# A change to a kernel

A Trainium2 kernel in raw Bass. Each change is traced through the code before it is run; then its result is given, and at the end why.

## The inputs

From the reference program:

~~~python
D_MODEL = 1024
BATCH = 1
SEQ = 256
DEPTH = 2
HEAD_DIM = 64
MIX_WIDTH = D_MODEL
DIFF_WIDTH = MIX_WIDTH // 2
DIFF_HEADS = DIFF_WIDTH // (2 * HEAD_DIM)
SWA_WIDTH = MIX_WIDTH - DIFF_WIDTH
SWA_Q_HEADS = SWA_WIDTH // HEAD_DIM
SWA_KV_HEADS = 2
SWA_GROUP = SWA_Q_HEADS // SWA_KV_HEADS
WINDOW = 128
BLOCK = 128
D_FF = ((8 * D_MODEL // 3 + 127) // 128) * 128
ROPE_THETA = 10000.0
ALPHA = (2.0 * DEPTH) ** 0.25
BETA = (8.0 * DEPTH) ** -0.25
LN_EPS = 1e-5
RMS_EPS = 1e-5
DQ = DIFF_HEADS * 2 * HEAD_DIM
DK = DIFF_HEADS * 2 * HEAD_DIM
DV = DIFF_HEADS * 2 * HEAD_DIM
SQ = SWA_Q_HEADS * HEAD_DIM
SK = SWA_KV_HEADS * HEAD_DIM
SV = SWA_KV_HEADS * HEAD_DIM
IN_COLS = DQ + DK + DV + SQ + SK + SV
CHUNK = 64
D_A = D_MODEL // 2
S5_H = 16
S5_G = D_A // S5_H
S5_P = 64
DT_MIN = 1e-3
DT_MAX = 1e-1
D_B = D_MODEL - D_A
POOL_WINDOWS = (2, 4, 8, 16)
POOL_GROUPS = len(POOL_WINDOWS)
POOL_C = D_B // POOL_GROUPS
SB_HEADS = 16
SB_HEAD_DIM = D_MODEL // SB_HEADS
TOP_K = 2
def setup_inputs(seed=0):
    out = dict(first_inputs(seed))
    for name, value in second_inputs(seed + 1).items():
        if name != "x":
            out[name + "_2"] = value
    return out
def setup_inputs(seed=0):
    import zlib
    import numpy as np
    out = dict(_drawn_inputs(seed))
    spreads = {}
    factors = {'swa_sink': 8.0,
     's5_lambda_re_2': 8.0,
     's5_b_im_2': 2.894,
     's5_c_re_2': 2.69,
     's5_c_im_2': 3.368,
     'ln_ffn_g_2': 3.963}
    for name, (base, spread) in spreads.items():
        noise = np.random.default_rng([zlib.crc32(name.encode()), seed]).standard_normal(out[name].shape)
        drawn = base * np.exp(spread * noise) if base else spread * noise
        out[name] = jnp.asarray(drawn.astype(out[name].dtype))
    for name, factor in factors.items():
        out[name] = (out[name] * factor).astype(out[name].dtype)
    return out
~~~

## The kernel

This version passes the check below. Parts that the changes do not touch are left out, as marked.

~~~python
import math
from contextlib import ExitStack, contextmanager
import numpy as np
import concourse.bass as bass
from concourse import mybir
ALU = mybir.AluOpType
ACT = mybir.ActivationFunctionType
F32 = mybir.dt.float32
F32R = mybir.dt.float32r
I32 = mybir.dt.int32
AX_X = mybir.AxisListType.X
P = 128
T = 256
TT = T // P
# ... lines 15 to 17 left out
D_FF = ((8 * D // 3 + 127) // 128) * 128
HALF = 256
FF_STEPS = D_FF // HALF
UNIT = 2048
RAW = 6
SPLIT = 3
AHEAD = 2
ALPHA = (2.0 * DEPTH) ** 0.25
LN_EPS = 1e-5
RMS_EPS = 1e-5
HD = 64
SCALE = HD ** -0.5
FAR = -1e30
DIFF_HEADS = 4
SWA_Q = 8
WINDOW = 128
N_EXPERTS = 16
D_EXPERT = 512
# ... lines 36 to 41 stand in the diff
S5_TILES = G5 * P5 // P
POOL_WINDOWS = (2, 4, 8, 16)
SLOTS = P
ELSEWHERE = 4096.0
TWO_PI = 2.0 * math.pi
PI_IN = 3.1415925
ROUND = 1.5 * 2.0 ** 23
TP_HI = 6.28125
TP_MID = float(np.float32(TWO_PI - TP_HI) * 1.0)
TP_MID = math.floor((TWO_PI - TP_HI) * 2.0 ** 21) / 2.0 ** 21
TP_LO = TWO_PI - TP_HI - TP_MID
GELU_C = 2.0 * math.sqrt(2.0 / math.pi)
# ... lines 54 to 66 left out
        before = dict(self.n)
# ... lines 68 to 81 left out
class FeedForward(Gated):
    def __init__(self, w_in, w_out):
        v = w_in.rearrange("(u k p) (g j c) -> g u j p k c", p=P, u=2, g=2, c=HALF)
        super().__init__(v[0], v[1], w_out.rearrange("(j k p) c -> j p k c", p=P, k=2), FF_STEPS, 2)
# ... lines 86 to 97 left out
class Experts(Gated):
    def __init__(self, w1, w3, w2):
        ins = [w.rearrange("e (u k p) (j c) -> u j e p k c", p=P, u=2, c=HALF) for w in (w1, w3)]
        super().__init__(*ins, w2.rearrange("e (j k p) c -> j e p k c", p=P, k=2), MOE_STEPS, 1)
        self.experts = True
    def pick(self, v, i, j):
        e, half = i + j // EXPERT_STEPS, j % EXPERT_STEPS
        if isinstance(e, int):
            return v[half, e]
        return v[half, bass.ds(e, 1)].rearrange("o p k c -> (o p) k c")
# ... lines 108 to 111 left out
def program(nc, a, out):
    with ExitStack() as ctx:
# ... lines 114 to 119 left out
        raw = [sb(f"raw{i}", [P, UNIT]) for i in range(RAW)]
        hi = [sb(f"w_hi{i}", [P, UNIT], F32R) for i in range(SPLIT)]
        lo = [sb(f"w_lo{i}", [P, UNIT], F32R) for i in range(SPLIT)]
        x = sb("x_rows", [P, TT, D])
# ... lines 124 to 131 left out
        stats = sb("stats", [P, TT, 2, 6])
# ... lines 133 to 145 left out
        before = sb("before", [P, N_EXPERTS, N_EXPERTS])
# ... lines 147 to 151 left out
        y_bank = [[bank(f"y{t}{c}") for c in range(2)] for t in range(TT)]
        h_bank = [bank(f"h{t}") for t in range(TT)]
        turn_bank = [bank(f"turn{t}") for t in range(TT)]
        unit_loaded = [sem(f"unit_loaded{i}") for i in range(RAW)]
        hi_ready = sem("hi_ready")
        lo_ready = sem("lo_ready")
# ... lines 158 to 163 left out
        y_half = sem("y_half")
# ... lines 165 to 176 left out
        dve_link = sem("dve_link")
# ... lines 178 to 246 left out
        def _(sp):
            seen = Tally(sp)
            n = [0]
            def load(*pieces):
                s = n[0] % RAW
                if n[0] >= RAW:
                    sp.wait_ge(lo_ready, seen(lo_ready))
                k = pieces[0].shape[1]
                dst = raw[s][:, :].rearrange("p (k c) -> p k c", k=k)
# ... lines 256 to 259 left out
            def load_gated(w):
# ... lines 261 to 267 left out
                with seen.loop(w.rounds, [(lo_ready, 6)]) as i:
# ... lines 269 to 295 left out
            s = n[0] % RAW
            sp.wait_ge(lo_ready, seen(lo_ready))
            sp.dma_start(raw[s][:, 0:P], a["p_2"][0, 0, 0:P, 0:P]).then_inc(unit_loaded[s], 32)
# ... lines 299 to 394 left out
        def _(pool):
# ... lines 396 to 425 left out
            pool.memset(minus_half[:, :], -0.5).then_inc(const_made, 1)
            pool.memset(half_pi[:, :], math.pi / 2).then_inc(const_made, 1)
            pool.memset(swa_mask[:, :, :], 0.0).then_inc(pool_link, 1)
            pool.memset(causal[:, :], 0.0).then_inc(pool_link, 1)
            pool.memset(before[:, :, :], 1.0).then_inc(pool_link, 1)
            pool.wait_ge(pool_link, seen(pool_link, 3))
            pool.affine_select(out=swa_mask[:, 0, :], in_=swa_mask[:, 0, :], compare_op=ALU.is_ge, fill=FAR,
                               base=WINDOW, pattern=[[-1, T]], channel_multiplier=1).then_inc(const_made, 1)
            pool.affine_select(out=swa_mask[:, 1, :], in_=swa_mask[:, 1, :], compare_op=ALU.is_ge, fill=FAR,
                               base=WINDOW - P, pattern=[[1, T]], channel_multiplier=-1).then_inc(const_made, 1)
            pool.affine_select(out=causal[:, P:T], in_=causal[:, P:T], compare_op=ALU.is_gt, fill=FAR, base=0,
                               pattern=[[-1, P]], channel_multiplier=1).then_inc(const_made, 1)
# ... lines 438 to 444 stand in the diff
                    link(pool.tensor_scalar(rstd[:, t], moments[:, t, 1:2], eps, None, ALU.add))
                    pool.tensor_tensor(rstd[:, t], rstd[:, t], minus_half[:, 0:1], ALU.pow).then_inc(rstd_ready, 1)
            def next_ln(g, b):
# ... lines 448 to 460 stand in the diff
                    link(pool.affine_select(out=tri_ones[:, 0:P], in_=tri_ones[:, 0:P], compare_op=ALU.is_ge, fill=0.0,
                                            base=0, pattern=[[1, P]], channel_multiplier=-1))
                    pool.affine_select(out=tri_ones[:, 0:P], in_=tri_ones[:, 0:P], compare_op=ALU.not_equal,
                                       fill=-ELSEWHERE, base=0, pattern=[[-1, P]], channel_multiplier=1)\
                        .then_inc(const_made, 1)
                    for i, n in enumerate(("re", "im")):
# ... lines 467 to 473 stand in the diff
                else:
                    next_ln(a["ln_mix_g_2"][0], a["ln_mix_b_2"][0])
            def load_p(l):
                load(h[:, :, :], a["p_2"][l, 0].rearrange("(t p) c -> p t c", p=P), p_loaded)
            load_p(0)
            for i in range(S5_TILES):
                q, b = i % 4, i % 2
                pool.wait_ge(scan_ready, seen(scan_ready))
                if i >= 2:
                    pool.wait_ge(y_part, seen(y_part))
# ... lines 484 to 496 stand in the diff
        def mm3(pe, dst, left, right, start, stop):
            pe.matmul(dst, left[0], right[0], start=start, stop=False)
            pe.matmul(dst, left[0], right[1], start=False, stop=False)
            return pe.matmul(dst, left[1], right[0], start=False, stop=stop)
        @block.tensor
        def _(pe):
            seen = Tally(pe)
            n = [0]
            def unit(k):
                s = n[0] % SPLIT
                n[0] += 1
                pe.wait_ge(lo_ready, seen(lo_ready))
                return [w[s][:, :].rearrange("p (k c) -> p k c", k=k) for w in (hi, lo)]
            def xt_part(k, t):
                return xt_hi[:, k, t * P:(t + 1) * P], xt_lo[:, k, t * P:(t + 1) * P]
            def tile(banks, parts=2, half=None, late=None):
                if late is not None:
                    w = []
                    for t in range(TT):
                        if t == 1:
                            pe.wait_ge(xt_lo_ready, seen(xt_lo_ready, 2))
                        for u in range(2):
                            if t == 0 and u == 1:
                                late()
                            if t == 0:
                                w.append(unit(4))
                            for k in range(4):
                                mm = mm3(pe, banks[t][:, :], xt_part(4 * u + k, t), (w[u][0][:, k], w[u][1][:, k]),
                                         u == 0 and k == 0, u == 1 and k == 3)
                            if t == 1:
                                mm.then_inc(unit_used, 1)
                        if t == 0 and half is not None:
                            mm.then_inc(half, 1)
                    return
                for u in range(parts):
                    w = unit(KD // parts)
                    width = UNIT // (KD // parts)
                    for t in range(TT):
                        for k in range(KD // parts):
                            mm = mm3(pe, banks[t][:, 0:width], xt_part(u * (KD // parts) + k, t), (w[0][:, k], w[1][:, k]),
                                     u == 0 and k == 0, u == parts - 1 and k == KD // parts - 1)
                        if t == 0 and u == parts - 1 and half is not None:
# ... lines 539 to 545 stand in the diff
                    pe.wait_ge(p_loaded, seen(p_loaded, 16))
                else:
                    pe.wait_ge(h_ready, seen(h_ready, TT))
                for k in range(2):
                    for t in range(TT):
                        mm = pe.transpose(turn_bank[0][:, k * T + t * P:k * T + (t + 1) * P], h[:, t, k * P:(k + 1) * P],
                                          ident[:, :])
                mm.then_inc(h_turned, 1)
            def down(first, last):
                w = unit(2)
                pe.wait_ge(ht_lo_ready, seen(ht_lo_ready))
                for t in range(TT):
                    for c in range(2):
                        for k in range(2):
# ... lines 560 to 567 stand in the diff
                    tile(h_bank, half=half, late=late if j == 0 else None)
                    if j > 0:
                        down(j == 1, False)
                    turn_h()
                for j in range(w.peeled + 1):
                    step(j)
                with seen.loop(w.rounds, [(lo_ready, 6), (h_ready, 2 * TT), (ht_lo_ready, 2)]):
                    step(w.peeled + 1)
                    step(w.peeled + 2)
                n[0] += 6 * (w.rounds - 1)
                down(False, True)
            def turn_to_xt(src, ready, also=None):
                def turn(t):
                    if also is not None:
                        pe.wait_ge(also, seen(also))
                    for b in range(2):
                        if ready is x_ready or ready is not None and b == 0:
# ... lines 585 to 611 left out
            def hybrid(l, late):
                for j in range(5):
                    if j >= 2:
                        pe.wait_ge(tile_taken, seen(tile_taken, TT))
                    tile([y_bank[t][j % 2] for t in range(TT)], parts=1 if j == 3 else 2, late=late if j == 0 else None)
# ... lines 617 to 635 left out
                def pv(i):
                    pe.wait_ge(pt_ready, seen(pt_ready))
                    t = i % 2
                    for c in range(1 if i < 8 else 2):
                        if i < 8:
                            dst = y_bank[t][0][:, (i // 2) * P:(i // 2 + 1) * P]
                            cols = slice((i // 2) * P, (i // 2 + 1) * P)
                        else:
                            head = 2 * ((i - 8) // 2) + c
                            dst = y_bank[t][1][:, head * HD:(head + 1) * HD]
# ... lines 646 to 653 left out
                matrix(late=turn_to_xt(mix, mix_ready, swa_out))
            def stick_breaking(late):
                for j in range(6):
                    tile([y_bank[t][j % 2] for t in range(TT)], late=late if j == 0 else None)
# ... lines 658 to 661 left out
                banks = [y_bank[t][c] for t in range(TT) for c in range(2)]
# ... lines 663 to 692 left out
            def s5_and_pool(late):
                tile([y_bank[t][0] for t in range(TT)], late=late)
# ... lines 695 to 707 left out
                tile([y_bank[t][1] for t in range(TT)])
# ... lines 709 to 712 left out
                for g in range(4):
                    for k in range(TT):
                        mm = pe.matmul(y_bank[1][g // 2][:, (g % 2) * T:(g % 2 + 1) * T],
# ... lines 716 to 726 left out
                def outputs(i):
# ... lines 728 to 731 left out
                    for at, (left, right) in enumerate(terms):
                        mm = pe.matmul(y_bank[c // 2][c % 2][32 * q:32 * q + 32, 0:T],
# ... lines 734 to 757 left out
            def before_experts(late):
                pe.wait_ge(rw_lo_ready, 1)
                for t in range(TT):
                    if t == 1:
                        late()
# ... lines 763 to 767 left out
                for j in range(2):
                    tile([y_bank[t][j] for t in range(TT)])
# ... lines 770 to 790 left out
            def gathered_experts(l):
# ... lines 792 to 816 left out
                    for c in range(2):
                        for k in range(2):
                            mm = mm3(pe, z[c][:, :], (ht_hi[:, k, 0:SLOTS], ht_lo[:, k, 0:SLOTS]),
                                     [v[:, k, c * 512:(c + 1) * 512] for v in w], first and k == 0, not first and k == 1)
                    mm.then_inc(done, 1)
                def scatter(b, first, last):
                    pe.wait_ge(ye_lo_ready[l], seen(ye_lo_ready[l], 2))
                    if first:
                        pe.wait_ge(tile_taken, seen(tile_taken, TT))
                    for t in range(TT):
                        for c in range(2):
                            for part in range(2):
# ... lines 829 to 836 stand in the diff
                    gate_up(pair, b, 0)
                    pe.wait_ge(turn_taken[l], seen(turn_taken[l]))
                    k = 4 * b + 2 * s
                    if next_:
                        if k == 0:
                            pe.wait_ge(slots_ready[l], seen(slots_ready[l]))
                        gather(k, 1 - pair, turn)
                    gate_up(pair, b, 1)
                    if next_:
                        pe.wait_ge(xe_ready[l], seen(xe_ready[l]))
                        gather(k + 1, 1 - pair, turn)
                    if s == 1:
# ... lines 849 to 879 left out
                with seen.loop(SLOT_ROUNDS, [(lo_ready, 24), (h_ready, 8 * TT), (ht_lo_ready, 8), (slots_ready[l], 2),
# ... lines 881 to 891 left out
            late = turn_to_xt(x, None)
            for l in range(DEPTH):
                gated(ff[l][0], late=late)
                hybrid(l, turn_to_xt(x, x_ready))
                gated(ff[l][1], late=turn_to_xt(x, x_ready))
                late = turn_to_xt(x, x_ready)
            for l in range(DEPTH):
                (s5_and_pool, stick_breaking)[l](late)
                before_experts(turn_to_xt(x, x_ready))
                experts(l)
                if l < DEPTH - 1:
                    late = turn_to_xt(x, x_ready)
        @block.scalar
        def _(act):
# ... lines 906 to 914 left out
            def split(times=1):
                times, early[0] = times - early[0], 0
                for _ in range(times):
                    s, r = n[0] % SPLIT, n[0] % RAW
                    act.wait_ge(unit_loaded[r], seen(unit_loaded[r], 32))
                    if n[0] >= SPLIT:
                        act.wait_ge(unit_used, seen(unit_used))
                    act.activation(hi[s][:, :], raw[r][:, :], ACT.Copy).then_inc(hi_ready, 1)
                    n[0] += 1
            def wait_units():
                act.wait_ge(unit_used, n[0] - AHEAD)
            def gated(w, half=first_half, aside=()):
                def silu(t):
                    act.activation(gate_act[:, t], h_bank[t][:, 0:HALF], ACT.Silu).then_inc(gate_ready, 1)
                def step(j):
                    split(1 if j == 0 else 2)
                    act.wait_ge(half, seen(half))
# ... lines 932 to 942 left out
                with seen.loop(w.rounds, [(s, 32) for s in unit_loaded] + [(unit_used, 6), (half, 2), (h_turned, 2)]):
# ... lines 944 to 946 left out
                if w is not moe[-1]:
# ... lines 948 to 982 left out
            def hybrid(l):
# ... lines 984 to 1000 left out
                for i in range(18):
# ... lines 1002 to 1005 left out
                    if i in (11, 12):
# ... lines 1007 to 1009 left out
                        for d in range(DIFF_HEADS):
                            ins = act.activation(rot[:, t, d * P:(d + 1) * P], y_bank[t][0][:, d * P:(d + 1) * P],
# ... lines 1012 to 1014 left out
                for t in range(TT):
                    act.activation(mix[:, t, 512:D], y_bank[t][1][:, :], ACT.Copy).then_inc(swa_out, 1)
                turned_to_xt(after_norm=False)
                split(4)
            def stick_breaking():
# ... lines 1020 to 1052 left out
                for b in range(4):
                    act.activation(xt_hi[:, 2 * b:2 * b + 2, :],
                                   y_bank[b // 2][b % 2][:, :].rearrange("p (k t) -> p k t", k=2), ACT.Copy)\
# ... lines 1056 to 1066 left out
            def s5_and_pool():
# ... lines 1068 to 1089 left out
                for b in range(2):
                    act.activation(ab_t[:, 4 + 2 * b:6 + 2 * b, :], y_bank[1][b][:, :].rearrange("p (g t) -> p g t", g=2),
# ... lines 1092 to 1125 left out
            def before_experts(l):
# ... lines 1127 to 1131 left out
                for j in range(2):
                    split(2)
                    wait_units()
                    for t in range(TT):
                        act.activation(ple_gate[:, t, j * 512:(j + 1) * 512], y_bank[t][j][:, :], ACT.Sigmoid)\
# ... lines 1137 to 1211 left out
                act.preload_act_table(ACT.Sigmoid)
                turned_to_xt()
                before_experts(l)
                experts(l)
                if l < DEPTH - 1:
                    act.preload_act_table_set("natural_log_exp_and_others")
                    turned_to_xt()
        @block.vector
        def _(dve):
            seen = Tally(dve)
            n = [0]
            def link(ins):
                ins.then_inc(dve_link, 1)
# ... lines 1225 to 1230 stand in the diff
                times, early[0] = times - early[0], 0
                for _ in range(times):
                    s, r = n[0] % SPLIT, n[0] % RAW
                    dve.wait_ge(hi_ready, seen(hi_ready))
# ... lines 1235 to 1240 stand in the diff
                dve.wait_ge(ht_hi_ready, seen(ht_hi_ready))
                dve.tensor_tensor(ht_lo[:, :, :].rearrange("p k t -> p (k t)"), turn_bank[0][:, :],
                                  ht_hi[:, :, :].bitcast(F32).rearrange("p k t -> p (k t)"), ALU.subtract)\
                    .then_inc(ht_lo_ready, 1)
            def gated(w, aside=()):
                def step(i, j):
                    split(1 if j == 0 else 2)
                    for t in range(TT):
                        dve.wait_ge(gate_ready, seen(gate_ready))
                        up = h_bank[t][:, HALF:2 * HALF]
                        if w.experts:
                            e = i + j // EXPERT_STEPS
                            g = gates[:, t, e:e + 1] if isinstance(e, int) else gates[:, t, bass.ds(e, 1)]
                            ins = dve.scalar_tensor_tensor(out=h[:, t], in0=up, scalar=g, in1=gate_act[:, t],
                                                           op0=ALU.mult, op1=ALU.mult)
                        else:
                            ins = dve.tensor_tensor(h[:, t], up, gate_act[:, t], ALU.mult)
                        ins.then_inc(h_ready, 1)
                    split()
                    low_h()
                for j in range(w.peeled + 1):
                    step(0, j)
                    if 0 < j <= len(aside):
                        aside[j - 1]()
                with seen.loop(w.rounds, [(hi_ready, 6), (gate_ready, 2 * TT), (ht_hi_ready, 2)]) as i:
                    step(i, w.peeled + 1)
# ... lines 1267 to 1282 stand in the diff
                    link(dve.scalar_tensor_tensor(out=x[:, t, :], in0=x[:, t, :], scalar=moments[:, t, 0:1],
                                                  in1=ln_gb[:, 0, :], op0=ALU.subtract, op1=ALU.mult))
                    dve.wait_ge(rstd_ready, seen(rstd_ready))
                    for c in range(2):
# ... lines 1287 to 1304 stand in the diff
                scaled(1)
                if done is x_ready:
                    split_early()
                    low_xt(1)
            def low_xt(t):
                for b in range(2):
                    dve.wait_ge(xt_hi_ready, seen(xt_hi_ready))
                    at = (slice(None), slice(4 * b, 4 * b + 4), slice(t * P, (t + 1) * P))
                    dve.tensor_tensor(xt_lo[at], turn_bank[b][:, :].rearrange("p (k t) -> p k t", k=4),
                                      xt_hi[at].bitcast(F32), ALU.subtract).then_inc(xt_lo_ready, 1)
            def reduce_angle(dst, src, whole):
                link(dve.tensor_scalar(whole, src, 1.0 / TWO_PI, ROUND, ALU.mult, ALU.add))
                link(dve.tensor_scalar(whole, whole, ROUND, None, ALU.subtract))
# ... lines 1318 to 1320 left out
            def make_lambda():
# ... lines 1322 to 1328 left out
                for l in range(DEPTH):
                    link(dve.tensor_tensor(lam[:, l:l + 1], lam_e[:, l, 0:1], lam_e[:, l, 1:2], ALU.subtract))
# ... lines 1331 to 1346 left out
            def rotate(t, src, heads, dsts, done):
# ... lines 1348 to 1351 left out
                dve.tensor_tensor(by_sin[:, :, 0:32], src[:, :, 32:64], sin[:, :, 0:32], ALU.mult).then_inc(dve_link, 1)
                dve.tensor_tensor(by_sin[:, :, 32:64], src[:, :, 0:32], sin[:, :, 32:64], ALU.mult).then_inc(dve_link, 1)
                dve.tensor_tensor(by_cos, src, cos, ALU.mult).then_inc(tile_taken, 1)
                dve.wait_ge(dve_link, seen(dve_link, 2))
# ... lines 1356 to 1359 left out
                if done is dve_link:
                    dve.wait_ge(dve_link, seen(dve_link))
            def hybrid(l):
                for j in range(5):
                    split(1 if j == 3 else 2)
                    wait_units()
                    for t in range(TT):
                        bank_ = y_bank[t][j % 2]
                        if j < 3:
                            rotate(t, bank_[:, :].rearrange("p (h d) -> p h d", h=8), 8,
                                   [qk[:, t, j * 512:(j + 1) * 512].rearrange("p (h d) -> p h d", h=8)], dve_link)
# ... lines 1371 to 1397 left out
                def probs(i):
# ... lines 1399 to 1402 left out
                    if i < 8:
                        link(dve.reciprocal(inv[:, b], sums[:, b]))
                        link(dve.tensor_scalar(p1[:, b, 1], e1[:, b, 1], inv[:, b, 1:2], lam[:, l:l + 1], ALU.mult, ALU.mult))
                        dve.scalar_tensor_tensor(out=p1[:, b, 0], in0=e1[:, b, 0], scalar=inv[:, b, 0:1], in1=p1[:, b, 1],
                                                 op0=ALU.mult, op1=ALU.subtract).then_inc(prob_ready, 1)
# ... lines 1408 to 1413 left out
                for i in range(17):
                    if i < 16:
                        maxima(i)
                    if i >= 1:
                        probs(i - 1)
                    if i in (14, 15):
                        if i == 14:
                            dve.wait_ge(sub_rstd, seen(sub_rstd))
                        t = i - 14
                        for d in range(DIFF_HEADS):
                            at = slice(d * P, (d + 1) * P)
                            ins = dve.scalar_tensor_tensor(out=mix[:, t, at], in0=y_bank[t][0][:, at],
                                                           scalar=srs[:, t, d:d + 1], in1=sub_g[:, l], op0=ALU.mult,
                                                           op1=ALU.mult)
# ... lines 1428 to 1434 stand in the diff
                    wait_units()
                    for t in range(TT):
                        if j < 4:
                            dve.tensor_copy(qk_row[:, j % 2, t], y_bank[t][j % 2][:, :]).then_inc(row_ready, 1)
                        else:
                            dve.tensor_copy(v2[:, t, (j - 4) * 512:(j - 3) * 512], y_bank[t][j % 2][:, :])\
                                .then_inc(tile_taken, 1)
                seen(tile_taken, 2 * TT)
                def masked(i):
                    b, n_keys = i % 2, (i % 2 + 1) * P
                    if i >= 2:
                        dve.wait_ge(w_ready, seen(w_ready))
# ... lines 1447 to 1451 left out
                def exponents(i):
# ... lines 1453 to 1459 left out
                    for c in range(2):
                        dve.tensor_tensor_scan(w2[:, b, c, 0:n_keys][:, ::-1], before[:, 1, 0:1].broadcast_to([P, n_keys]),
                                               soft[:, b, c, 0:n_keys][:, ::-1], 0.0, ALU.mult, ALU.add).then_inc(dve_link, 1)
                    dve.wait_ge(dve_link, seen(dve_link, 2))
                    dve.tensor_tensor(z, z, w2[:, b, :, 0:n_keys], ALU.subtract).then_inc(arg_ready, 1)
                for i in range(17):
                    if i < 16:
                        masked(i)
                    if i >= 1:
                        exponents(i - 1)
                for b in range(4):
                    dve.wait_ge(xt_hi_ready, seen(xt_hi_ready))
# ... lines 1472 to 1478 stand in the diff
                    .then_inc(rw_lo_ready, 1)
                dve.wait_ge(s5_act, seen(s5_act))
                link(dve.tensor_tensor(ang5, lam_im, dt5, ALU.mult))
                dve.tensor_tensor(tmpa, lam_re, dt5, ALU.mult).then_inc(s5_dve, 1)
                reduce_angle(r5, ang5, k5).then_inc(s5_dve, 1)
                dve.wait_ge(s5_dve, 2)
                link(dve.tensor_scalar(phi5, r5, 1.0 / TWO_PI, None, ALU.mult))
                link(dve.tensor_tensor(den, lam_re, lam_re, ALU.mult))
                link(dve.tensor_tensor(tmpb, lam_im, lam_im, ALU.mult))
                link(dve.tensor_tensor(den, den, tmpb, ALU.add))
                link(dve.reciprocal(den, den))
                dve.wait_ge(s5_act, seen(s5_act, 3))
                link(dve.tensor_tensor(lbr, mag5, cos5, ALU.mult))
                link(dve.tensor_tensor(lbi, mag5, sin5, ALU.mult))
                link(dve.tensor_scalar(lbr, lbr, 1.0, None, ALU.subtract))
                for f, (u, v), op in ((fre, (lam_re, lam_im), ALU.add), (fim, (lam_im, lam_re), ALU.subtract)):
                    link(dve.tensor_tensor(tmpa, lbr, u, ALU.mult))
                    link(dve.tensor_tensor(tmpb, lbi, v, ALU.mult))
                    first, second = (tmpa, tmpb) if op is ALU.add else (tmpb, tmpa)
                    link(dve.tensor_tensor(f, first, second, op))
                    link(dve.tensor_tensor(f, f, den, ALU.mult))
            def s5_matrices():
# ... lines 1501 to 1504 left out
                for ri in range(2):
                    link(dve.tensor_tensor(bb_tmp[:, 0], b_nat[:, ri], f_re, ALU.mult))
                    link(dve.tensor_tensor(bb_tmp[:, 1], b_nat[:, 1 - ri], f_im, ALU.mult))
                    for g in range(2):
                        r = slice(P5 * g, P5 * g + P5)
                        link(dve.tensor_tensor(bb_wide[r, ri, :, 16 * g:16 * g + 16], bb_tmp[r, 0], bb_tmp[r, 1],
                                               ALU.subtract if ri == 0 else ALU.add))
# ... lines 1512 to 1515 left out
            def s5_and_pool():
                def angles_of(c):
# ... lines 1518 to 1520 left out
                    link(dve.tensor_scalar(th[:, 1], th[:, 0], ROUND, ROUND, ALU.add, ALU.subtract))
                    dve.tensor_tensor(th[:, 0], th[:, 0], th[:, 1], ALU.subtract).then_inc(turns_ready, 1)
                for j in range(2):
# ... lines 1524 to 1528 left out
                    for t in range(TT):
                        dve.tensor_copy(ab_row[:, t, j * 512:(j + 1) * 512], y_bank[t][j][:, :]).then_inc(row_ready, 1)
                def gelu(c, part):
                    if part == 0:
                        dve.wait_ge(y_part, 4 * (c + 1))
                        dve.scalar_tensor_tensor(out=y5[:, c], in0=ab_t[:, c], scalar=d_skip[:, c:c + 1],
                                                 in1=y_bank[c // 2][c % 2][:, 0:T],
# ... lines 1536 to 1543 left out
                    else:
                        dve.wait_ge(xt_hi_ready, seen(xt_hi_ready))
                        dve.tensor_tensor(xt_lo[:, c, :], y5[:, c], xt_hi[:, c, :].bitcast(F32), ALU.subtract)\
                            .then_inc(xt_lo_ready, 1)
                for c in range(4):
# ... lines 1549 to 1551 left out
                    if c == 1:
                        dve.wait_ge(xt_hi_ready, seen(xt_hi_ready))
                        for g in range(4):
                            ins = dve.scalar_tensor_tensor(out=xt_lo[:, 4 + g, :],
                                                           in0=turn_bank[g // 2][:, (g % 2) * T:(g % 2 + 1) * T],
                                                           scalar=pool_scale[:, g:g + 1], in1=xt_hi[:, 4 + g, :].bitcast(F32),
                                                           op0=ALU.mult, op1=ALU.subtract)
                        ins.then_inc(xt_lo_ready, 1)
                    for q in range(4):
# ... lines 1561 to 1565 left out
                        for j in range(2):
                            dve.tensor_tensor(m5[:, j], bu, trig[c % 2][:, j, q:q + 1, :].broadcast_to([P, 2, T]), ALU.mult)\
                                .then_inc(dve_link, 1)
                        dve.wait_ge(dve_link, seen(dve_link, 2))
                        dve.tensor_tensor(m5[:, 0, 0], m5[:, 0, 0], m5[:, 1, 1], ALU.add).then_inc(dve_link, 1)
                        dve.tensor_tensor(m5[:, 0, 1], m5[:, 0, 1], m5[:, 1, 0], ALU.subtract).then_inc(dve_link, 1)
                        dve.wait_ge(dve_link, seen(dve_link, 2))
# ... lines 1573 to 1579 left out
                            gelu(c - 1, q - 2)
                        if c >= 2 and q < 2:
                            gelu(c - 2, q + 2)
                for c, part in ((2, 2), (3, 0), (2, 3), (3, 1), (3, 2), (3, 3)):
                    gelu(c, part)
                split()
                for b in range(2):
                    two = slice(2 * b, 2 * b + 2)
                    dve.wait_ge(s5_act, seen(s5_act))
                    dve.tensor_tensor(y5[:, two], y5[:, two], g5[:, two], ALU.mult).then_inc(s5_dve, 1)
                for b in range(2):
                    two = slice(2 * b, 2 * b + 2)
# ... lines 1592 to 1598 stand in the diff
                    dve.wait_ge(const_made, 8)
                dve.tensor_copy(tri.rearrange("p a c -> p (a c)"), tri_ones).then_inc(dve_link, 1)
                link(dve.tensor_copy(ident_r, ident[:, :]))
                dve.wait_ge(dve_link, seen(dve_link))
                dve.wait_ge(route_sig, seen(route_sig, TT))
                bias = router_b.rearrange("p (o e) -> p o e", o=1).broadcast_to([P, TT, N_EXPERTS])
                link(dve.tensor_tensor(r_sel, r_s, bias, ALU.add))
                four = r_sel.rearrange("p t (g e) -> p (t g) e", g=N_GROUPS)
                for i, (u, v, op) in enumerate(((0, 1, ALU.max), (0, 1, ALU.min), (2, 3, ALU.max), (2, 3, ALU.min))):
                    dve.tensor_tensor(r_two[:, i], four[:, :, u], four[:, :, v], op).then_inc(dve_link, 1)
                dve.wait_ge(dve_link, seen(dve_link, 4))
                dve.tensor_tensor(r_two[:, 4], r_two[:, 0], r_two[:, 2], ALU.max).then_inc(dve_link, 1)
                dve.tensor_tensor(r_two[:, 5], r_two[:, 0], r_two[:, 2], ALU.min).then_inc(dve_link, 1)
                dve.tensor_tensor(r_two[:, 6], r_two[:, 1], r_two[:, 3], ALU.max).then_inc(dve_link, 1)
                dve.wait_ge(dve_link, seen(dve_link, 3))
# ... lines 1614 to 1616 left out
                def rank(values, t, n_values, dst):
# ... lines 1618 to 1620 left out
                    dve.tensor_tensor(g, others, mine, ALU.is_gt).then_inc(dve_link, 1)
                    dve.tensor_tensor(q, others, mine, ALU.is_equal).then_inc(dve_link, 1)
                    dve.wait_ge(dve_link, seen(dve_link, 2))
# ... lines 1624 to 1641 left out
                dve.tensor_tensor(gates_r[:, 1], gates[:, :, :], gates_r[:, 0].bitcast(F32), ALU.subtract)\
                    .then_inc(gates_ready, 1)
                for t in range(TT):
                    split()
                    if t == 0:
                        dve.wait_ge(x_high, seen(x_high, TT))
                    dve.tensor_tensor(xr[:, 1, t], x[:, t, :], xr[:, 0, t].bitcast(F32), ALU.subtract)
                split()
                low_h()
                dve.wait_ge(placed, l + 1)
                dve.tensor_scalar(slot_of, h_bank[0][:, 0:TT * N_EXPERTS].rearrange("p (t e) -> p t e", t=TT), ELSEWHERE,
                                  None, ALU.add).then_inc(dve_link, 1)
                link(dve.tensor_reduce(most, h_bank[0][:, TT * N_EXPERTS:(TT + 1) * N_EXPERTS], AX_X, ALU.max))
                dve.wait_ge(dve_link, seen(dve_link))
                dve.tensor_scalar(overflow[:, :], most, SLOTS + 0.5, None, ALU.is_gt).then_inc(overflow_known, 1)
                for pair in range(2):
                    pick_slots(l, 2 * pair, pair)
# ... lines 1659 to 1665 stand in the diff
                        at = slice(c * 512, (c + 1) * 512)
                        ins = dve.tensor_tensor(ple_gate[:, t, at], y_bank[t][c][:, :], ple_gate[:, t, at], ALU.mult)
                        if c == 0:
                            link(ins)
                    ins.then_inc(tile_taken, 1)
                    dve.wait_ge(tile_taken, seen(tile_taken))
                    link(dve.scalar_tensor_tensor(out=x[:, t, :], in0=x[:, t, :], scalar=ALPHA, in1=ple_gate[:, t, :],
                                                  op0=ALU.mult, op1=ALU.add))
            def pick_slots(l, e, pair):
                for b in range(2):
                    for t in range(TT):
                        at = e + b
# ... lines 1678 to 1691 left out
            def gathered_experts(l):
# ... lines 1693 to 1696 left out
                def low_ye():
                    for c in range(2):
                        dve.wait_ge(ye_hi_ready[l], seen(ye_hi_ready[l]))
                        at = slice(c * 512, (c + 1) * 512)
                        dve.tensor_tensor(ye[:, 1, at], z[c][:, :], ye[:, 0, at].bitcast(F32), ALU.subtract)\
                            .then_inc(ye_lo_ready[l], 1)
                def step(e, pair, b, s, prev=True, next_=True, after_next=True):
# ... lines 1704 to 1714 left out
                    dve.tensor_tensor(ht_lo[:, :, 0:SLOTS], turn[:, 0:2 * SLOTS].rearrange("p (k c) -> p k c", k=2),
                                      ht_hi[:, :, 0:SLOTS].bitcast(F32), ALU.subtract).then_inc(ht_lo_ready, 1)
# ... lines 1717 to 1724 left out
                        for s in range(2):
                            step(e + b, pair, b, s, prev or b == 1, next_, after_next)
                dve.wait_ge(first_gates[l], 1)
                gates_by_slot(0, 0)
                pair_of_experts(0, 0, prev=False)
                with seen.loop(SLOT_ROUNDS, [(hi_ready, 24), (gate_ready, 8 * TT), (ht_hi_ready, 8), (turn_taken[l], 8),
                                             (ye_hi_ready[l], 8)]) as i:
                    pair_of_experts(4 * i + 2, 1)
                    pair_of_experts(4 * i + 4, 0)
                n[0] += 24 * (SLOT_ROUNDS - 1)
                pair_of_experts(10, 1)
                pair_of_experts(12, 0, after_next=False)
# ... lines 1737 to 1743 stand in the diff
            for l in range(DEPTH):
                gated(ff[l][0], aside=(make_lambda, make_angles) if l == 0 else ())
                norm(3 * l, 2 * ALPHA, x_ready)
                hybrid(l)
                norm(3 * l + 1, ALPHA, x_ready)
                gated(ff[l][1], aside=(s5_parameters, s5_matrices) if l == DEPTH - 1 else ())
                norm(3 * l + 2, 2 * ALPHA, x_ready)
            for l in range(DEPTH):
                (s5_and_pool, stick_breaking)[l]()
                norm(6 + 2 * l, ALPHA, x_ready)
                before_experts(l)
                experts(l)
# ... lines 1756 to 1792 left out
~~~

## The check

Each version is built for the chip and then run in the instruction-level simulator with its race detector on. The run must end, and the outputs must be finite and agree with the reference within bounds. A version can fail by a data race, a semaphore race, a deadlock, NaN or inf, wrong values, a read of memory that it has not written, or a refusal by the build. The simulator fills memory that was never written with NaN and refuses most reads of bytes that still belong to an earlier tile. The race detector takes semaphore waits and drains, with what follows from them, as order. Queue order serves between TensorE's matmuls and transposes, except in the row-tile case below; on another engine it does not order a compute instruction's write after an earlier compute instruction's read, whatever the distance. It also counts as data races, when nothing orders them, two engines on one PSUM bank and 32-partition quadrant, reads included; two matmuls from different row tiles of one tiling mode into one bank and quadrant; and two Pool instructions in which different Q7 cores both read or both write the same 16 partitions, the cores being counted from each operand's start partition. A wait on an engine's compute instruction covers its earlier compute instructions. Most reads of SBUF or PSUM bytes last written under another tensor's name are refused, padding included.

## Change 1, to the kernel above

~~~diff
--- before.py
+++ after.py
@@ -36,6 +36,12 @@
 EXPERT_STEPS = D_EXPERT // HALF
 MOE_STEPS = N_EXPERTS * EXPERT_STEPS
 N_GROUPS = 4
+FF_UNITS = 3 * FF_STEPS
+HYBRID_UNITS = 13
+S5_UNITS = 9
+STICK_UNITS = 16
+PLE_UNITS = 5
+MOE_UNITS = 3 * MOE_STEPS
 SLOT_ROUNDS = (N_EXPERTS - 8) // 4
 PLE = 256
 G5, P5, H5 = 32, 64, 16
@@ -438,7 +444,18 @@
             pool.affine_select(out=before[:, :, :], in_=before[:, :, :], compare_op=ALU.is_gt, fill=0.0, base=0,
                                pattern=[[1, N_EXPERTS], [-1, N_EXPERTS]], channel_multiplier=0).then_inc(const_made, 1)
             pool.memset(qz1, 0.0).then_inc(zeroed, 1)
-            def ln_rstd(eps):
+            used = [0]
+            def split_low(units):
+                used[0] += units
+                n = used[0] + 1
+                s, r = n % SPLIT, n % RAW
+                pool.wait_ge(hi_ready, n + 1)
+                pool.wait_ge(lo_ready, n)
+                pool.tensor_tensor(lo[s][:, :], raw[r][:, :], hi[s][:, :].bitcast(F32), ALU.subtract)\
+                    .then_inc(lo_ready, 1)
+            def ln_rstd(eps, units=None):
+                if units is not None:
+                    split_low(units)
                 pool.wait_ge(const_made, 7)
                 for t in range(TT):
                     pool.wait_ge(var_ready, seen(var_ready))
@@ -448,13 +465,13 @@
                 pool.wait_ge(x_ready, seen(x_ready, 2 * TT))
                 load_ln(g, b)
             for l in range(DEPTH):
-                ln_rstd(4 * LN_EPS)
+                ln_rstd(4 * LN_EPS, FF_UNITS)
                 next_ln(a["ln_g"][l, 1], a["ln_b"][l, 1])
                 pool.wait_ge(squares, seen(squares, TT))
                 link(pool.tensor_scalar(srs, ssq, 1.0 / P, RMS_EPS, ALU.mult, ALU.add))
                 pool.tensor_tensor(srs, srs, minus_half[:, 0:1].broadcast_to([P, TT, DIFF_HEADS]), ALU.pow)\
                     .then_inc(sub_rstd, 1)
-                ln_rstd(LN_EPS)
+                ln_rstd(LN_EPS, HYBRID_UNITS)
                 next_ln(a["ln_g"][l, 2], a["ln_b"][l, 2])
                 if l == DEPTH - 1:
                     link(pool.memset(tri_ones, 1.0))
@@ -467,7 +484,7 @@
                         load(b_nat[:, i], a[f"s5_b_{n}_2"][0].rearrange("(i g) p h -> (g p) i h", g=2), s5_loaded)
                         load(c_nat[:, i], a[f"s5_c_{n}_2"][0].rearrange("(c g) h p -> (g h) c p", c=4), s5_loaded)
                     load(pool_mat, a["window_matrices"], s5_loaded)
-                ln_rstd(4 * LN_EPS)
+                ln_rstd(4 * LN_EPS, FF_UNITS)
                 if l < DEPTH - 1:
                     next_ln(a["ln_g"][l + 1, 0], a["ln_b"][l + 1, 0])
                     pool.memset(qz1, 0.0).then_inc(zeroed, 1)
@@ -484,13 +501,13 @@
                 for j in range(2):
                     pool.tensor_tensor(n5[b][:, j], s5[:, b], trig[i // 4 % 2][:, j, q:q + 1, :].broadcast_to([P, 2, T]),
                                        ALU.mult).then_inc(st_ready, 1)
-            ln_rstd(LN_EPS)
+            ln_rstd(LN_EPS, S5_UNITS)
             next_ln(a["ln_ffn_g_2"][0], a["ln_ffn_b_2"][0])
-            ln_rstd(LN_EPS)
+            ln_rstd(LN_EPS, PLE_UNITS + MOE_UNITS)
             next_ln(a["ln_mix_g_2"][1], a["ln_mix_b_2"][1])
             pool.memset(qz2, 0.0).then_inc(zeroed, 1)
             load_p(1)
-            ln_rstd(LN_EPS)
+            ln_rstd(LN_EPS, STICK_UNITS)
             next_ln(a["ln_ffn_g_2"][1], a["ln_ffn_b_2"][1])
             ln_rstd(LN_EPS)
             pool.wait_ge(gb_loaded, 2 * 16 * 10)
@@ -539,7 +556,7 @@
                             mm.then_inc(half, 1)
                     mm.then_inc(unit_used, 1)
             def matrix(late=None):
-                tile([y_bank[t][0] for t in range(TT)], late=late)
+                tile([y_bank[t][0] for t in range(TT)], half=y_half, late=late)
                 tile([y_bank[t][1] for t in range(TT)], half=y_half)
             def turn_h(p=False):
                 if p:
@@ -560,8 +577,8 @@
                             left = ht_hi[:, k, t * P:(t + 1) * P], ht_lo[:, k, t * P:(t + 1) * P]
                             right = [v[:, k, c * 512:(c + 1) * 512] for v in w]
                             mm = mm3(pe, y_bank[t][c][:, :], left, right, first and k == 0, last and k == 1)
-                    if t == 0 and last:
-                        mm.then_inc(y_half, 1)
+                        if t == 0 and last:
+                            mm.then_inc(y_half, 1)
                 mm.then_inc(unit_used, 1)
             def gated(w, half=first_half, late=None):
                 def step(j):
@@ -829,8 +846,8 @@
                                 mm = pe.matmul(y_bank[t][c][:, :], pick_t[:, b, t * P:(t + 1) * P],
                                                ye[:, part, c * 512:(c + 1) * 512], start=first and part == 0,
                                                stop=last and part == 1)
-                        if t == 0 and last:
-                            mm.then_inc(y_half, 1)
+                            if t == 0 and last:
+                                mm.then_inc(y_half, 1)
                     if last:
                         mm.then_inc(unit_used, 1)
                 def step(pair, b, s, prev=True, next_=True):
@@ -1225,6 +1242,7 @@
                 dve.wait_ge(dve_link, seen(dve_link))
             early = [0]
             def split_early():
+                dve.wait_ge(lo_ready, n[0])
                 split()
                 early[0] = 1
             def split(times=1):
@@ -1235,6 +1253,9 @@
                     dve.tensor_tensor(lo[s][:, :], raw[r][:, :], hi[s][:, :].bitcast(F32), ALU.subtract)\
                         .then_inc(lo_ready, 1)
                     n[0] += 1
+            def leave_split():
+                seen(hi_ready)
+                n[0] += 1
             def wait_units():
                 dve.wait_ge(unit_used, n[0] - AHEAD)
             def low_h():
@@ -1267,16 +1288,17 @@
                     step(i, w.peeled + 2)
                 n[0] += 6 * (w.rounds - 1)
                 if w is not moe[-1]:
-                    split()
+                    leave_split()
             def norm(k, coef, done, split_ahead=AHEAD):
                 def residual(t, c):
                     v = x[:, t, c * 512:(c + 1) * 512]
                     dve.scalar_tensor_tensor(out=v, in0=v, scalar=coef, in1=y_bank[t][c][:, :],
                                              op0=ALU.mult, op1=ALU.add).then_inc(dve_link, 1)
+                def statistics(t, c):
+                    dve.wait_ge(dve_link, seen(dve_link))
+                    dve.bn_stats(stats[:, t, c, :], x[:, t, c * 512:(c + 1) * 512]).then_inc(dve_link, 1)
                 def variance(t):
-                    for c in range(2):
-                        dve.bn_stats(stats[:, t, c, :], x[:, t, c * 512:(c + 1) * 512]).then_inc(dve_link, 1)
-                    dve.wait_ge(dve_link, seen(dve_link, 2))
+                    dve.wait_ge(dve_link, seen(dve_link))
                     dve.bn_aggr(moments[:, t, :], stats[:, t].rearrange("p c s -> p (c s)")).then_inc(var_ready, 1)
                     dve.wait_ge(var_ready, seen(var_ready))
                 def scaled(t):
@@ -1287,18 +1309,20 @@
                         v = x[:, t, c * 512:(c + 1) * 512]
                         dve.scalar_tensor_tensor(out=v, in0=v, scalar=rstd[:, t, 0:1], in1=ln_gb[:, 1, c * 512:(c + 1) * 512],
                                                  op0=ALU.mult, op1=ALU.add).then_inc(done, 1)
-                dve.wait_ge(y_half, seen(y_half))
                 for c in range(2):
+                    dve.wait_ge(y_half, seen(y_half))
                     residual(0, c)
-                dve.wait_ge(dve_link, seen(dve_link, 2))
+                    statistics(0, c)
+                seen(dve_link)
                 variance(0)
                 dve.wait_ge(unit_used, n[0] - split_ahead)
                 residual(1, 0)
                 dve.wait_ge(gb_loaded, 32 * (k + 1))
-                dve.wait_ge(dve_link, seen(dve_link))
                 scaled(0)
                 residual(1, 1)
-                dve.wait_ge(dve_link, seen(dve_link))
+                for c in range(2):
+                    statistics(1, c)
+                seen(dve_link)
                 variance(1)
                 if done is x_ready:
                     low_xt(0)
@@ -1428,7 +1452,8 @@
                         ins.then_inc(mix_ready, 1)
                 for t in range(TT):
                     low_xt(t)
-                split(4)
+                split(3)
+                leave_split()
             def stick_breaking():
                 for j in range(6):
                     split(2)
@@ -1472,7 +1497,8 @@
                     dve.tensor_tensor(xt_lo[:, 2 * b:2 * b + 2, :],
                                       y_bank[b // 2][b % 2][:, :].rearrange("p (k t) -> p k t", k=2),
                                       xt_hi[:, 2 * b:2 * b + 2, :].bitcast(F32), ALU.subtract).then_inc(xt_lo_ready, 1)
-                split(4)
+                split(3)
+                leave_split()
             def s5_parameters():
                 dve.wait_ge(rw_hi_ready, 1)
                 dve.tensor_tensor(rw_lo[:, :, :], router_w, rw_hi[:, :, :].bitcast(F32), ALU.subtract)\
@@ -1592,7 +1618,8 @@
                     dve.wait_ge(xt_hi_ready, seen(xt_hi_ready))
                     dve.tensor_tensor(xt_lo[:, two, :], y5[:, two], xt_hi[:, two, :].bitcast(F32), ALU.subtract)\
                         .then_inc(xt_lo_ready, 1)
-                split(4)
+                split(3)
+                leave_split()
             def before_experts(l):
                 split(1)
                 if l == 0:
@@ -1659,7 +1686,7 @@
                 split()
                 for t in range(TT):
                     if t == 0:
-                        dve.wait_ge(y_half, seen(y_half))
+                        dve.wait_ge(y_half, seen(y_half, 2))
                     else:
                         wait_units()
                     for c in range(2):
@@ -1737,7 +1764,7 @@
                 pair_of_experts(14, 1, next_=False, after_next=False)
                 low_ye()
                 if l < DEPTH - 1:
-                    split()
+                    leave_split()
             for t in range(TT):
                 split()
                 low_xt(t)
~~~

### Trace

1. The diff, hunk by hunk.
   - Unit constants: new Python integers only.
   - Pool `split_low`: one Pool subtract into `lo[s]`, waiting on `hi_ready` and `lo_ready`, incrementing `lo_ready`; `ln_rstd` calls it with phase sizes.
   - PE `matrix`, `down`, `scatter`: `y_half` is now incremented per column half of row tile 0.
   - DVE `split_early`: new wait on `lo_ready`. `leave_split` advances tally and `n` without an instruction, and replaces one `split` per phase end.
   - DVE `norm`: `bn_stats` moves into `statistics(t, c)`; the waits on `dve_link` and `y_half` are re-cut.
   - `before_experts`: the `y_half` wait takes 2.

2. Do the unit constants match the index that DVE skips? `D_FF` is 2816, so `FF_STEPS` is 11 and `FF_UNITS` 33. DVE enters the first `gated` with n = 2, does 1+1 at j = 0 and 3 on ten more steps, giving n = 34, then `leave_split` skips index 34. Pool has used = 33, n = 34. They agree.

3. Hybrid: n is 35 after the skip and 36 after `split_early`. The tiles take 2+2+2+1+2 = 9 less one early, giving 44; `split(3)` gives 47 and index 47 is left. Pool: 33+13+1 = 47. The next feed-forward leaves 80; Pool has 79+1. After both layers used is 158. S5 (part of its splits is left out) should leave 168, matching 158+9+1. The experts phase gives 167+101+1 = 269, and the sticks 268+16+1 = 285; DVE reaches 271 + 11 + 3 = 285. The last MoE leaves nothing, and the last `ln_rstd(LN_EPS)` passes no units.

4. Can `lo_ready` be met by different increments, now that two engines raise it? Pool waits `lo_ready` at n, so the first n increments precede its own. DVE's next split is `split_early`, whose `dve.wait_ge(lo_ready, n[0])` requires n+1 with n already advanced. For index 34: DVE reaches 34, Pool makes 35, DVE then makes 36. The increments form a chain.

5. Are Pool's bytes safe? `pool.wait_ge(hi_ready, n + 1)` follows ACT's `activation` into `hi[s]`, which itself waited on `unit_loaded` and `unit_used`, so raw is filled and the PE has left `lo[s]`. PE waits on `lo_ready` before reading. SP's reload of raw also waits on `lo_ready`. All operands are in SBUF, which GpSimd can reach, and all start at partition 0, so each Q7 core stays on its own 16 partitions. Whether the builder accepts a Pool producer of an F32R operand is something the Trainium skill does not say; DVE uses the same form of operands.

6. Does Pool's wait hang? Pool needs ACT's split of index 34, which needs its `unit_loaded` and `unit_used` near 32. The removed DVE split waited on the same `hi_ready` value before the norm, so no new cycle appears in the printed lines.

7. `y_half`: in `matrix` the late path increments after the u loop at t = 0, and the second tile at u = 1, t = 0; two in all. `down` now increments after the k loop for each c, `scatter` after the part loop for each c; two in each case. `norm` waits once per c, and `before_experts` takes `seen(y_half, 2)`. The call that feeds the latter is left out. Residual(0, 0) reads `y_bank[0][0]` while PE moves on to other banks, so no bank is shared there.

8. Now `norm`, counting `dve_link` from a balanced base b. Each call of `seen` with no number adds one, as `link` shows (one increment, one wait).
   - c = 0: `residual(0, 0)` increments to b+1. `statistics` waits `seen` = b+1, which covers it; `bn_stats` then raises b+2, and nobody takes that in the tally.
   - c = 1: `residual(0, 1)` is the third increment, b+3. `statistics(0, 1)` runs `dve.wait_ge(dve_link, seen(dve_link))` with the tally at b+2.
   - b+2 is reached by `residual(0, 0)` and `bn_stats` of c = 0. `residual(0, 1)` is not needed for it.

9. Does anything else stand between `residual(0, 1)` and `bn_stats(stats[:, 0, 1, :], x[:, 0, 512:1024])`? The `y_half` wait comes before the residual, and no drain or other wait is printed after it. The residual writes x[:, 0, 512:1024]; bn_stats reads the same bytes. The VectorE page of the Trainium skill warns that the pipeline flush does not make a same-engine read-after-write safe without a semaphore. The later `seen(dve_link)` takes b+3 in the tally without waiting, and `variance(0)` waits b+4; that balances totals but comes after the read.

10. The rest of `norm`: `residual(1, 0)` increments to b+5. The removed `dve.wait_ge(dve_link, seen(dve_link))` used to take it. Inside `scaled(0)`, `link` raises b+6 but waits only `seen` = b+5, met by `residual(1, 0)`. The next instructions read `v`, a half of `x[:, 0, :]`, as in0, just written by that linked instruction; between them stands only `dve.wait_ge(rstd_ready, ...)`, which Pool raises from `var_ready` and which does not depend on the linked instruction. A second unordered read of x results.

11. Row tile 1: `residual(1, 1)` is b+7; `statistics(1, 0)` waits b+6, which covers `residual(1, 0)`; its bn_stats makes b+8. `statistics(1, 1)` waits b+7, covering `residual(1, 1)`. Its bn_stats makes b+9, the bare `seen` takes b+8, and `variance(1)` waits b+9. This half is ordered, and no wait exceeds its increments, so nothing hangs.

12. Weighing: the Pool split and the `y_half` counts hold on the printed lines. The two short waits in `norm` do not depend on the schedule: the threshold is one too low at `statistics(0, 1)` in the first norm, and again in `scaled(0)`. The race detector should report the x read after an unordered write on DVE, before any value is compared.

Verdict before the run: it fails with a data race (chance of passing: 6 in 100).

### Result

The version failed with a data race.

~~~text
RaceCondition: Single-core race (core 0)
READ(x_rows) without proper synchronization with prior op WRITE(x_rows) which is DVE instruction #96, but this READ is only synchronized with DVE instructions through #95.
Prior Instruction I-12482 : DVE TensorScalarPtr wait:S[y_half]>=2 out=[dt.float32@x_rows_set+512:[[2048, 128], [1, 512]]] in=[dt.float32@x_rows_set+512:[[2048, 128], [1, 512]], 2.8284271247461903, dt.float32@y01_set:[[512, 128], [1, 512]]] op0=AluOpType.mult reverse0=False op1=AluOpType.add reverse1=False apply_transpose=False is_tensor_scalar_addr=False is_scalar_tensor_tensor=True is_tensor_tensor_scan=False negate_second_output=False  update:S[dve_link]++1
Current Instruction I-12484 : DVE BNStats wait:S[dve_link]>=22 out=[dt.float32@stats_set+6:[[24, 128], [1, 6]]] in=[dt.float32@x_rows_set+512:[[2048, 128], [1, 512]]]  update:S[dve_link]++1
~~~

## Trying a fix

Step 8 found this: instruction #96 is `residual(0, 1)`, the third increment of the norm, and `bn_stats` waits S[dve_link]>=22 where 23 is needed. Step 10's short wait in `scaled(0)` is the same slip. The tally needs its bare `seen(dve_link)` before each of these waits.

~~~diff
--- before.py
+++ after.py
@@ -1312,16 +1312,17 @@
                 for c in range(2):
                     dve.wait_ge(y_half, seen(y_half))
+                    if c == 1:
+                        seen(dve_link)
                     residual(0, c)
                     statistics(0, c)
-                seen(dve_link)
                 variance(0)
                 dve.wait_ge(unit_used, n[0] - split_ahead)
                 residual(1, 0)
                 dve.wait_ge(gb_loaded, 32 * (k + 1))
+                seen(dve_link)
                 scaled(0)
                 residual(1, 1)
                 for c in range(2):
                     statistics(1, c)
-                seen(dve_link)
                 variance(1)
                 if done is x_ready:
~~~

From base b, the row 0 waits become b+1, b+3 and b+4; the link in `scaled(0)` waits b+6; the row 1 waits are b+7, b+8 and b+9. Each threshold has already been issued, so none hangs, and nine increments still meet nine counts. The remaining risk is a fault hidden so far in the Pool split's unit indices or in a left-out part of the expert phases; the printed counts agree. Chance of passing: 82 in 100.

The patched version passed the check.

The pass confirms that the re-counted `dve_link` waits order the x reads in `norm`; the patched version was not run on a chip. It cures the fault and keeps the change's parts. `statistics(1, 1)` now also waits for the `bn_stats` of `statistics(1, 0)`, b+8 where b+7 would do. No run tested the bare `seen(dve_link)` before `scaled(0)` alone. The forecast's nine increments run up to `variance(1)`; the link in `scaled(1)` is a tenth.

## Why change 1 failed

The rule that decides the case is the check's: on DVE, only a wait or a drain, with what follows from it, orders a read after an earlier write. Before the change, `dve.wait_ge(dve_link, seen(dve_link, 2))` stood after both residuals of row tile 0 and covered them together. The Trainium skill's VectorE page says that the flush after an operation does not make a same-engine read after write safe, so this class of hazard is real on a chip. Its measured cases are a per-partition scalar and a tile's tail; whether this `bn_stats` would read stale data is not shown.

The trace in hindsight. The forecast of a data race was right. Steps 8 and 9 decided it, on the very pair that the message names, and they hold. Step 10's second race in `scaled(0)` follows from the code, but no run showed it; the patched version closes it with a bare `seen(dve_link)`, which raises the threshold of the linked wait. The S5 split count in step 3 and the feeder of the `before_experts` wait in step 7 rested on left-out lines. The patched version keeps the Pool split and the `y_half` counts and passes, which settles those doubts for the simulator only.

To carry over. When a shared counter's waits are re-cut so that instructions interleave differently, recount increments against each wait's threshold at every read or write that depends on an earlier instruction. A balanced total at the end, or a tally advanced without a wait, does not show that this earlier instruction is covered.
